# A change to a kernel

A Trainium2 kernel in raw Bass. Each change is traced through the code before it is run; then its result is given, and at the end why.

## The inputs

From the reference program:

~~~python
D_MODEL = 1024
BATCH = 1
SEQ = 1024
DEPTH = 1
MIX_WIDTH = D_MODEL
SGU_WIDTH = MIX_WIDTH // 2
SGU_GROUPS = 8
SGU_GROUP_DIM = SGU_WIDTH // SGU_GROUPS
CHUNK = 128
DIFF_WIDTH = MIX_WIDTH - SGU_WIDTH
DIFF_HEADS = 4
DIFF_HEAD_DIM = DIFF_WIDTH // (2 * DIFF_HEADS)
DIFF_V_DIM = 2 * DIFF_HEAD_DIM
Q_BLOCK = 128
REL_BUCKETS = 32
REL_MAX_DIST = 128
PEER_HEADS = 8
PEER_N_KEYS = 128
PEER_EXPERTS = PEER_N_KEYS * PEER_N_KEYS
PEER_TOPK = 16
PEER_KEY_DIM = 256
PEER_HALF = PEER_KEY_DIM // 2
PEER_TOKEN_BLOCK = 128
IN_COLS = 2 * SGU_WIDTH + 3 * DIFF_WIDTH
N_ADA = 6
EPS = 1e-6
kernel_name = "hybrid_sgu_diffattn_peer_block"
_drawn_inputs = setup_inputs
def setup_inputs(seed: int = 0) -> dict:
    key = jax.random.key(seed)
    ks = jax.random.split(key, 20)
    f32 = jnp.float32
    D = D_MODEL
    nrm = lambda k, shape, s: jax.random.normal(k, shape, f32) * s
    return {
        "x": nrm(ks[0], (BATCH, SEQ, D), 1.0),
        "c": nrm(ks[1], (BATCH, D), 1.0),
        "w_ada": nrm(ks[2], (DEPTH, D, N_ADA * D), 0.5 * D ** -0.5),
        "b_ada": nrm(ks[3], (DEPTH, N_ADA * D), 0.01),
        "norm_g": 1.0 + nrm(ks[4], (DEPTH, 4, D), 0.05),
        "w_in": nrm(ks[5], (DEPTH, D, IN_COLS), D ** -0.5),
        "sgu_ln_g": 1.0 + nrm(ks[6], (DEPTH, SGU_WIDTH), 0.05),
        "sgu_ln_b": nrm(ks[7], (DEPTH, SGU_WIDTH), 0.01),
        "sgu_w": nrm(ks[8], (DEPTH, SGU_GROUPS, CHUNK, CHUNK), CHUNK ** -0.5),
        "sgu_b": 1.0 + nrm(ks[9], (DEPTH, SGU_GROUPS, CHUNK), 0.1),
        "diff_lambda": nrm(ks[10], (DEPTH, 4, DIFF_HEAD_DIM), 0.1),
        "diff_subln_g": 1.0 + nrm(ks[11], (DEPTH, DIFF_V_DIM), 0.05),
        "rel_bias": nrm(ks[12], (REL_BUCKETS, DIFF_HEADS), 0.5),
        "w_out": nrm(ks[13], (DEPTH, MIX_WIDTH, D), MIX_WIDTH ** -0.5),
        "peer_w_query": nrm(ks[14], (DEPTH, D, PEER_HEADS * PEER_KEY_DIM), D ** -0.5),
        "peer_sub_keys": nrm(ks[15], (DEPTH, PEER_HEADS, 2, PEER_N_KEYS, PEER_HALF), PEER_HALF ** -0.5),
        "peer_u": nrm(ks[16], (DEPTH, PEER_EXPERTS, D), D ** -0.5),
        "peer_v": nrm(ks[17], (DEPTH, PEER_EXPERTS, D), D ** -0.5),
    }
def setup_inputs(seed=0):
    import zlib
    import numpy as np
    out = dict(_drawn_inputs(seed))
    spreads = {}
    factors = {'sgu_ln_b': 5.417}
    for name, (base, spread) in spreads.items():
        noise = np.random.default_rng([zlib.crc32(name.encode()), seed]).standard_normal(out[name].shape)
        drawn = base * np.exp(spread * noise) if base else spread * noise
        out[name] = __import__('jax').numpy.asarray(drawn.astype(out[name].dtype))
    for name, factor in factors.items():
        out[name] = (out[name] * factor).astype(out[name].dtype)
    return out
~~~

## The kernel

This version passes the check below. Parts that the changes do not touch are left out, as marked.

~~~python
import math
import concourse.bass as bass
from concourse import mybir
from contextlib import ExitStack
import numpy as np
F32 = mybir.dt.float32
F32R = mybir.dt.float32r
U32 = mybir.dt.uint32
I32 = mybir.dt.int32
ALU = mybir.AluOpType
ACT = mybir.ActivationFunctionType
AX = mybir.AxisListType
P = 128
D = 1024
DC = D // P
S = 1024
TT = S // P
HALF = 512
HEADS = 8
TOPK = 16
NKEY = 128
HC = 2 * HEADS
ETILES = NKEY
# ... lines 24 to 28 left out
NG = 3
# ... lines 30 to 33 left out
NBUF = 4
PICKS = HEADS * TOPK
# ... lines 36 to 39 left out
class Rows:
    STEPS = 2 * NG * PICKS
    U_STEPS = NG * PICKS
    def __init__(self, nc, ctx, h_rows, u_rows, v_rows):
# ... lines 44 to 46 left out
        self.buf = sb("fetched", [P, NBUF, D])
# ... lines 48 to 51 left out
        self.fetched = [sem(f"fetched{i}") for i in range(NBUF)]
        self.consumed, self.gelu_done, self.coef_done = sem("row_consumed"), sem("row_gelu"), sem("row_coef")
# ... lines 54 to 56 left out
    def fetch(self, pool, nc, n):
        table, tile, k = self.step(n)
        if table == 0 and k % TOPK == 0:
            pool.wait_ge(self.index_ready[tile], k // TOPK + 1)
        if n >= NBUF:
            pool.wait_ge(self.consumed, n - NBUF + 1)
        rows = (self.u_rows, self.v_rows)[table]
        nc.gpsimd.indirect_dma_start(self.buf[:, n % NBUF], None, rows,
                                     bass.IndirectOffsetOnAxis(ap=self.at[:, tile, k:k + 1], axis=0)).then_inc(self.fetched[n % NBUF], 16)
# ... lines 66 to 68 left out
    def use(self, dve, nc, n, total=None):
# ... lines 70 to 74 left out
        dve.wait_ge(self.fetched[n % NBUF], 16 * (n // NBUF + 1))
        if n:
            dve.wait_ge(self.consumed, n)
        row, pick = self.buf[:, n % NBUF], self.act[:, tile, k:k + 1]
# ... lines 79 to 86 left out
def row_schedule():
    per_slot = [2] * 16 + [2, 3] * 32 + [4] * 16 + [4, 3] * 16
    done, steps, gelu_at = HEAD_STEPS * HEADS, [], None
    for e, want in enumerate(per_slot):
        if done < Rows.U_STEPS:
            want = min(want, Rows.U_STEPS - done)
# ... lines 93 to 112 left out
def route_and_up(nc, h_hi, h_lo, stage, columns, ident, cols, keys_t, v_cols, v_in, a_in, g_raw, g_in, scores, act_d, gate_d, rows):
    with ExitStack() as ctx:
# ... lines 115 to 122 left out
        g_buf = sb("g_buf", [P, ETILES, GBLK])
# ... lines 124 to 164 left out
        last_n = NQ + ETILES - 1
        steps, in_up, gelu_at = row_schedule()
# ... lines 167 to 171 left out
        def _(sp):
# ... lines 173 to 196 left out
            for e in range(ETILES):
# ... lines 198 to 210 left out
            sp.wait_ge(lo_done, NQ + ETILES)
            for b in range(2):
                sp.dma_start(stage[:, (2 + b) * D:(3 + b) * D], v_cols[b]).then_inc(v_in[b], 16)
            for b in range(2):
                sp.wait_ge(res_out[b], 16 * ETILES // 2)
# ... lines 216 to 218 left out
        def _(act):
# ... lines 220 to 266 left out
            for e in range(ETILES):
# ... lines 268 to 270 left out
                if e == 2:
                    act.wait_ge(tile_routed, 1)
                    nc.scalar.activation(rows.gate[:], rows.gate[:], ACT.Exp).then_inc(exp_done, 1)
# ... lines 274 to 277 left out
                if e == gelu_at:
                    rows.gelu(act, nc)
# ... lines 280 to 363 left out
        def _(pool):
# ... lines 365 to 367 left out
            for n in range(in_up + NBUF):
                rows.fetch(pool, nc, n)
        @block.vector
        def _(dve):
            ch = Chain(dve, dve_step)
            def lo(n):
                dve.wait_ge(hi_done, n + 1)
                nc.vector.tensor_tensor(c_lo[:, n % 2], raw[:, n % 2], c_hi[:, n % 2].bitcast(F32), ALU.subtract).then_inc(lo_done, 1)
            def route(sc, idx_out, shifted_out):
# ... lines 377 to 407 left out
                ch.done(nc.vector.tensor_scalar(shifted_out, best[:], best[:, 0:1], None, ALU.subtract))
# ... lines 409 to 423 left out
            def row_head(tile, u):
                at = slice(u * TOPK, u * TOPK + TOPK)
                head = route([sc_out[:, c, tile] for c in range(2)], idx[:, :, at], rows.gate[:, tile, at])
                next(head)
                next(head)
                nc.vector.scalar_tensor_tensor(out=rows.at[:, tile, at], in0=idx[:, 1, at], scalar=float(NKEY), in1=idx[:, 0, at],
                                               op0=ALU.mult, op1=ALU.add).then_inc(rows.index_ready[tile], 1)
                dve.wait_ge(rows.index_ready[tile], u + 1)
            for u in range(HEADS):
# ... lines 433 to 440 left out
                for n in range(HEAD_STEPS * u, HEAD_STEPS * u + HEAD_STEPS):
                    rows.use(dve, nc, n)
# ... lines 443 to 455 left out
                ch.done(nc.vector.tensor_copy(rt[:, 0:2], idx[:]))
                normalise(rt[:, 2].rearrange("p (h k) -> p h k", h=HEADS), expd[:], HEADS)
                dve.sem_inc(gates_done, 1)
            def copy_turned(r):
                dve.wait_ge(turned, r + 1)
                if r >= 1:
                    dve.wait_ge(p_ready, 16 * r)
                    dve.wait_ge(q_ready, 16 * r)
                ch.done(nc.vector.tensor_copy(idx_t[:], ps_s[:, 1, 0:2]))
                ch.done(nc.vector.tensor_copy(gate_t[:], ps_s[:, 1, 2]))
                ch.done(nc.vector.tensor_scalar(minus_gate_t[:], ps_s[:, 1, 2], -1.0, None, ALU.mult))
                ch.sync()
                dve.sem_inc(turn_copied, 1)
            def first_hots(g):
                if g >= 2:
                    dve.wait_ge(g_done, g - 1)
                t0 = GT * (g % 16)
                nc.vector.tensor_tensor(first_hot[:, g % 2], iota[:].unsqueeze(1).to_broadcast([P, GT, NKEY]),
                                        idx_t[:, 0, t0:t0 + GT].unsqueeze(2).to_broadcast([P, GT, NKEY]), ALU.is_equal).then_inc(q_ready, 1)
            head = None
            for e in range(ETILES):
                if e >= 2 and e + NQ + 1 <= last_n:
                    lo(e + NQ + 1)
                r = e // 16 - 1
                if e % 16 == LAG - 17 and 0 <= r < ND:
                    copy_turned(r)
                if 0 <= e - LAG + 1 < GROUPS:
                    first_hots(e - LAG + 1)
                if e // 16 < ND:
                    if e % 2 == 0:
                        i = e // 2
                        at = slice(i % HEADS * TOPK, i % HEADS * TOPK + TOPK)
                        dve.wait_ge(sc_loaded[i % 2], 16 * (i // 2 + 1))
                        head = route([sc_in[:, i % 2, c] for c in range(2)], idx[:, :, at], shifted[:, at])
                    next(head)
                    if e % 16 == 15:
                        dve.sem_inc(tile_routed, 1)
                if e % 16 == 0 and 0 <= r < ND:
                    finish_gates(r)
                for n in range(*steps[e]):
                    rows.use(dve, nc, n)
                if e == 4:
                    dve.wait_ge(exp_done, 1)
                    gates = rows.gate[:].rearrange("p g (h k) -> p (g h) k", k=TOPK)
                    normalise(gates, gates, NG * HEADS)
                if e % 4 == 3:
                    ch.reset()
GROUP = 4
NGROUP = ETILES // GROUP
def gate_parts(gate_d, m):
    n = TD // GBLK // GROUP
    for i in range(GROUP):
        b = slice(n * i, n * i + n)
        yield b, gate_d[b, :, bass.ds(GROUP * m, GROUP), :].rearrange("b p j t -> p b (j t)")
def down_and_finish(nc, stage, act_d, gate_d, v_cols, v_in, a_in, g_raw, g_in, x_mid, gain, out, rows):
    with ExitStack() as ctx:
        sb = lambda n, s, d=F32: ctx.enter_context(nc.sbuf_tensor(n, s, d))
        sem = lambda n: ctx.enter_context(nc.semaphore(n))
        a_raw = stage[:, 0:2 * TD].rearrange("p (b t) -> p b t", b=2)
        x_rows = stage[:, 0:2 * D].rearrange("p (b n) -> p b n", b=2)
        v_raw = stage[:, 2 * D:4 * D].rearrange("p (b n) -> p b n", b=2)
        v_hi = sb("v_hi", [P, 2, GROUP, D], F32R)
        v_lo = sb("v_lo", [P, 2, GROUP, D], F32R)
        c_hi = sb("coef_hi", [P, 2, GROUP, TD], F32R)
        c_lo = sb("coef_lo", [P, 2, GROUP, TD], F32R)
        acc = sb("acc", [P, ND, D])
        row_sum = sb("row_sum", [P, NG, D])
        gained = rows.buf[:, 0:2]
        ss = sb("y_ss", [P, TT])
        rs = sb("y_rs", [P, TT])
        rr = sb("y_rr", [P, TT])
        eps = sb("y_eps", [P, 1])
        ps = ctx.enter_context(nc.psum_tensor("ps_y", [P, 4, 2, HALF], F32))
        coef, coef_hi, coef_lo = sem("coef"), sem("coef_hi_done"), sem("coef_lo_done")
        vhi_done, vlo_done = sem("vhi_done"), sem("vlo_done")
        group_mm, turn_mm, held_mm, turn_added = sem("group_mm"), sem("turn_mm"), sem("held_mm"), sem("turn_added")
        eps_ready = sem("y_eps_ready")
        x_in = [sem("x_in0"), sem("x_in1")]
        sq_done, root_done, inv_done, out_ready = sem("sq_done"), sem("root_done"), sem("inv_done"), sem("out_ready")
        stored = sem("stored")
# ... lines 536 to 541 stand in the diff
        flat = lambda d: slot(d).rearrange("p a b -> p (a b)")
        is_held = lambda t: NG <= t < NG + HELD
        summed = lambda t: row_sum[:, t] if t < NG else flat(t - NG) if is_held(t) else acc[:, t - NG]
        result = lambda t: row_sum[:, t] if t < NG else acc[:, t - NG]
        block = ctx.enter_context(nc.Block())
        @block.sync
        def _(sp):
            def gates_in(m, p, j):
                if j == 0 and not (isinstance(m, int) and m < 1):
                    sp.wait_ge(coef, GROUP * m)
                b, src = list(gate_parts(gate_d, m + 1))[j]
                sp.dma_start(g_raw[1 - p][:, b].rearrange("p b j t -> p b (j t)"), src).then_inc(g_in[1 - p], 16)
            def load(m, j):
                e = GROUP * m + j
                b = j % 2
                if isinstance(m, int) and m == 0 and j < 2:
                    return
                sp.wait_ge(coef_lo, e - 1)
                sp.dma_start(a_raw[:, b], act_d[bass.ds(e, 1)].rearrange("o p t -> (o p) t")).then_inc(a_in[b], 16)
                sp.wait_ge(vlo_done, e - 1)
                sp.dma_start(v_raw[:, b], v_cols[bass.ds(e, 1)].rearrange("o p d -> (o p) d")).then_inc(v_in[b], 16)
            def group(m, p, last=False):
                for j in range(GROUP):
                    load(m, j)
                    if not last:
                        gates_in(m, p, j)
            sp.wait_ge(rows.consumed, Rows.U_STEPS)
            group(0, 0)
            group(1, 1)
            with loop(nc, sp, 1, NGROUP // 2 - 1) as w:
                group(2 * w, 0)
                group(2 * w + 1, 1)
            group(NGROUP - 2, 0)
            group(NGROUP - 1, 1, last=True)
            for i, t in enumerate(final):
                if i >= 2:
                    sp.wait_ge(out_ready, i - 1)
                else:
                    sp.wait_ge(coef_lo, ETILES)
                sp.dma_start(x_rows[:, i % 2], x_mid[t * P:t * P + P]).then_inc(x_in[i % 2], 16)
                if i >= 1:
                    sp.wait_ge(out_ready, i)
                    sp.dma_start(out[final[i - 1] * P:final[i - 1] * P + P], result(final[i - 1])).then_inc(stored, 16)
            sp.wait_ge(out_ready, TT)
            sp.dma_start(out[final[-1] * P:final[-1] * P + P], result(final[-1])).then_inc(stored, 16)
            sp.wait_ge(stored, 16 * TT)
        @block.scalar
        def _(act):
            def split(m, p, j):
                b = j % 2
                act.wait_ge(v_in[b], 16 * (2 * m + j // 2 + 1))
                if not (isinstance(m, int) and m < 2):
                    act.wait_ge(group_mm, m - 1)
                nc.scalar.activation(v_hi[:, p, j], v_raw[:, b], ACT.Copy).then_inc(vhi_done, 1)
                act.wait_ge(coef, GROUP * m + j + 1)
                nc.scalar.activation(c_hi[:, p, j], a_raw[:, b], ACT.Copy).then_inc(coef_hi, 1)
            def two(w):
                for p in range(2):
                    for j in range(GROUP):
                        split(2 * w + p, p, j)
            if gelu_at is None:
                rows.gelu(act, nc)
            two(0)
            with loop(nc, act, 1, NGROUP // 2) as w:
                two(w)
            act.wait_ge(eps_ready, 1)
            for i, t in enumerate(final):
                if t < NG:
                    act.wait_ge(rows.consumed, Rows.STEPS)
                elif is_held(t):
                    act.wait_ge(held_mm, t - NG + 1)
                else:
                    act.wait_ge(turn_added, turns * (NGROUP - 1) + t - NG - HELD + 1)
                if i >= 2:
                    act.wait_ge(sq_done, i - 1)
                nc.scalar.activation(v_raw[:, i % 2], summed(t), ACT.Square, accum_out=ss[:, t:t + 1]).then_inc(sq_done, 1)
                act.wait_ge(sq_done, i + 1)
                nc.scalar.activation(rs[:, t:t + 1], ss[:, t:t + 1], ACT.Sqrt, bias=eps[:], scale=1.0 / D).then_inc(root_done, 1)
        @block.tensor
        def _(pe):
            def products(d, p, j, opens, closes):
                for i, (c, v) in enumerate(((c_hi, v_hi), (c_hi, v_lo), (c_lo, v_hi))):
                    for half in range(2):
                        mm = pe.matmul(slot(d)[:, half], c[:, p, j, d * P:d * P + P], v[:, p, j, half * HALF:half * HALF + HALF],
                                       start=opens and j == 0 and i == 0, stop=closes and j == GROUP - 1 and i == 2)
                return mm
            def tile(m, p, d, first=False, last=False):
                if d >= HELD:
                    if not (isinstance(m, int) and m == 0 and d == HELD):
                        pe.wait_ge(turn_added, turns * m + d - HELD)
                    for j in range(GROUP):
                        mm = products(d, p, j, True, True)
                    mm.then_inc(turn_mm, 1)
                    return
                for j in range(GROUP):
                    mm = products(d, p, j, first, last)
                if last:
                    mm.then_inc(held_mm, 1)
                elif d == tile_order[-1]:
                    mm.then_inc(group_mm, 1)
            def group(m, p, last=False):
                pe.wait_ge(coef_lo, GROUP * m + GROUP)
                pe.wait_ge(vlo_done, GROUP * m + GROUP)
                for d in tile_order:
                    tile(m, p, d, last=last)
            at_once = [HELD, 0, 1] if turns else tile_order
            for j in range(GROUP):
                pe.wait_ge(coef_lo, j + 1)
                pe.wait_ge(vlo_done, j + 1)
                for d in at_once:
                    mm = products(d, 0, j, True, d >= HELD)
                    if j == GROUP - 1 and d >= HELD:
                        mm.then_inc(turn_mm, 1)
            if turns:
                tile(0, 0, HELD + 1)
                tile(0, 0, 2, first=True)
            else:
                mm.then_inc(group_mm, 1)
            with loop(nc, pe, 0, NGROUP // 2 - 1) as w:
                group(2 * w + 1, 1)
                group(2 * w + 2, 0)
            group(NGROUP - 1, 1, last=True)
        @block.vector
        def _(dve):
            nc.vector.memset(eps[:], EPS).then_inc(eps_ready, 1)
            def add(m, i):
                d = HELD + i
                dve.wait_ge(turn_mm, turns * m + i + 1)
                if m == 0:
                    nc.vector.tensor_copy(acc[:, d], flat(d)).then_inc(turn_added, 1)
                    return
                dve.wait_ge(turn_added, turns * (m - 1) + i + 1)
                nc.vector.tensor_tensor(acc[:, d], flat(d), acc[:, d], ALU.add).then_inc(turn_added, 1)
            def use(n):
                rows.use(dve, nc, n, row_sum)
            def product(m, p, j, i=None):
                b = j % 2
                e = GROUP * m + j
                if j == 0:
                    dve.wait_ge(g_in[p], 16 * GROUP * (m // 2 + 1))
                dve.wait_ge(a_in[b], 16 * (2 * m + j // 2 + 1))
                a = a_raw[:, b].rearrange("p (k t) -> p k t", t=GBLK)
# ... lines 684 to 691 stand in the diff
                nc.vector.tensor_tensor(c_lo[:, p, j], a_raw[:, b], c_hi[:, p, j].bitcast(F32), ALU.subtract).then_inc(coef_lo, 1)
# ... lines 693 to 700 stand in the diff
                    product(m + 1, (m + 1) % 2, j, done if pair else None)
                    done += 2 * pair
                    if j % 2 == 0 and j // 2 < turns:
                        add(m, j // 2)
                    while done < due(m, j):
                        use(done)
                        done += 1
            for i, t in enumerate(final):
                if t < NG:
                    dve.wait_ge(rows.consumed, Rows.STEPS)
                elif is_held(t):
                    dve.wait_ge(sq_done, i + 1)
                else:
                    add(NGROUP - 1, t - NG - HELD)
                    dve.wait_ge(turn_added, turns * (NGROUP - 1) + t - NG - HELD + 1)
                if i >= 2:
                    dve.wait_ge(out_ready, i - 1)
                nc.vector.tensor_tensor(gained[:, i % 2], summed(t), gain[:], ALU.mult).then_inc(dve_step, 1)
                dve.wait_ge(root_done, i + 1)
                nc.vector.reciprocal(rr[:, t:t + 1], rs[:, t:t + 1]).then_inc(inv_done, 1)
                dve.wait_ge(inv_done, i + 1)
                dve.wait_ge(dve_step, i + 1)
                dve.wait_ge(x_in[i % 2], 16 * (i // 2 + 1))
                nc.vector.scalar_tensor_tensor(out=result(t), in0=gained[:, i % 2], scalar=rr[:, t:t + 1], in1=x_rows[:, i % 2],
# ... lines 725 to 732 stand in the diff
VD = 128
NADA = 6
NW = 4
NL = 3
LAM_INIT = 0.8 - 0.6 * math.exp(-0.3 * 0)
RB = 32
RLEN = 3 * P - 1
SGU_G = 8
SW = 512
class Weights:
    def __init__(self, nc, ctx, w_in, stage):
        sb = lambda n, d=F32: ctx.enter_context(nc.sbuf_tensor(n, [P, 2, DC, COLW], d))
        sem = lambda n: ctx.enter_context(nc.semaphore(n))
        self.source = w_in
        self.raw = stage[:].rearrange("p (b k n) -> p b k n", b=2, k=DC)
        self.hi, self.lo = sb("wi_hi", F32R), sb("wi_lo", F32R)
        self.loaded = [sem("wi_in0"), sem("wi_in1")]
        self.hi_done, self.lo_done = sem("wi_hi_done"), sem("wi_lo_done")
    def load(self, sp, g):
        if g >= 2:
            sp.wait_ge(self.lo_done, g - 1)
        sp.dma_start(self.raw[:, g % 2], self.source[g]).then_inc(self.loaded[g % 2], 16)
    def split_hi(self, nc, act, g):
        act.wait_ge(self.loaded[g % 2], 16 * (g // 2 + 1))
        nc.scalar.activation(self.hi[:, g % 2], self.raw[:, g % 2], ACT.Copy).then_inc(self.hi_done, 1)
    def split_lo(self, nc, dve, g):
        dve.wait_ge(self.hi_done, g + 1)
        nc.vector.tensor_tensor(self.lo[:, g % 2], self.raw[:, g % 2], self.hi[:, g % 2].bitcast(F32), ALU.subtract).then_inc(self.lo_done, 1)
class Columns:
    def __init__(self, nc, ctx, stage):
        sem = lambda n: ctx.enter_context(nc.semaphore(n))
        self.raw = stage[:, 2 * D:4 * D].rearrange("p (b k n) -> p b k n", b=2, k=DC)
        self.hi, self.lo = (ctx.enter_context(nc.sbuf_tensor(n, [P, 2, DC, P], F32R)) for n in ("col_hi", "col_lo"))
        self.loaded = [sem("col_in0"), sem("col_in1")]
        self.hi_done, self.lo_done = sem("col_hi_done"), sem("col_lo_done")
        self.ps = ctx.enter_context(nc.psum_tensor("ps_up", [P, 2, 2, HALF], F32))
def modulate_and_norm(nc, x, c_col, w_ada, b_ada, g_col, ident, ones, c_silu, x_t, mod_cols, gain1, gain2, w, z_t, z_n):
    with ExitStack() as ctx:
        sb = lambda n, s, d=F32: ctx.enter_context(nc.sbuf_tensor(n, s, d))
        sems = []
        def sem(n):
            sems.append(ctx.enter_context(nc.semaphore("f1_" + n)))
            return sems[-1]
        wbuf, xs = z_t[:, 0:NW], z_n
        modb = (gain1, gain2)
        squares = w.raw[:, 0, 0:D // COLW].rearrange("p k n -> p (k n)")
        bias = w.raw[:, 1].rearrange("p (i k) n -> p i (k n)", i=2)
        c_wide = sb("c_silu_wide", [P, DC, P])
        gcol = sb("g_col_s", [P, 4, DC])
        craw = sb("c_raw", [P, DC])
        ssq = sb("ssq", [P, TT])
        root = sb("x_root", [P, TT])
        inv = sb("x_inv", [P, TT])
        eps = sb("eps_f1", [P, 1])
        ps_m = ctx.enter_context(nc.psum_tensor("ps_m", [P, 2, HALF], F32))
        ps_c = ctx.enter_context(nc.psum_tensor("ps_c", [P, DC, P], F32))
        ps_x = ctx.enter_context(nc.psum_tensor("ps_x", [P, 2, DC, P], F32))
        c_in, g_in, b_in = sem("c_in"), sem("g_in"), sem("b_in")
        w_ld = [sem(f"w_in{i}") for i in range(NW)]
        x_ld = [sem(f"x_in{i}") for i in range(TT)]
        ready, silu_done, wide_done, ident_done = sem("ready"), sem("silu"), sem("wide"), sem("ident")
        chunk_used, mod_mm, mod_done, cols_mm, cols_done = map(sem, "chunk_used mod_mm mod_done cols_mm cols_done".split())
        sq_done, rt_done, inv_done, scaled, x_turned, x_copied = map(sem, "sq rt inv scaled turned copied".split())
        block = ctx.enter_context(nc.Block())
        @block.sync
        def _(sp):
            sp.dma_start(craw[:], c_col).then_inc(c_in, 16)
            for n in range(2 * DC):
                if n >= NW:
                    sp.wait_ge(chunk_used, n - NW + 1)
                sp.dma_start(wbuf[:, n % NW], w_ada[n // DC, n % DC]).then_inc(w_ld[n % NW], 16)
                if n == NW:
                    sp.dma_start(bias.rearrange("p a b -> p (a b)"), b_ada[0:1, 0:2 * D].to_broadcast([P, 2 * D])).then_inc(b_in, 16)
                    sp.dma_start(gcol[:], g_col).then_inc(g_in, 16)
            sp.wait_ge(sq_done, TT)
            w.load(sp, 0)
        @block.scalar
        def _(act):
            for t in range(TT):
                act.dma_start(xs[:, t], x[t * P:t * P + P]).then_inc(x_ld[t], 16)
# ... lines 813 to 897 left out
def in_project(nc, w, w_ada, b_ada, norm_g, g_col, ident, ones, c_silu, x_t, mod_cols, gain1, gain2, h_hi, h_lo, z_t, z_n, sgu_ln, spent):
    with ExitStack() as ctx:
        sb = lambda n, s, d=F32: ctx.enter_context(nc.sbuf_tensor(n, s, d))
        sem = lambda n: ctx.enter_context(nc.semaphore("f2_" + n))
        NG = 10
# ... lines 903 to 925 left out
        def _(sp):
# ... lines 927 to 932 left out
            def rows(r):
# ... lines 934 to 942 left out
            rows(0)
# ... lines 944 to 951 left out
            rows(1)
# ... lines 953 to 955 left out
            rows(2)
            rows(3)
# ... lines 958 to 1047 left out
        def _(dve):
            dve.sem_inc(mod_done, 1)
            def h_lo_part(k):
                dve.wait_ge(h_hid, k + 1)
                nc.vector.tensor_tensor(h_lo[:, k], x_t[:, k], h_hi[:, k].bitcast(F32), ALU.subtract).then_inc(h_lod, 1)
# ... lines 1053 to 1110 left out
            for t in range(TT):
                ch.done(nc.vector.tensor_scalar(z_n[:, t, 0:SW], z_n[:, t, 0:SW], mv[:, t, 0:1], lni[:, t:t + 1],
                                                ALU.subtract, ALU.mult))
# ... lines 1114 to 1119 left out
def mix(nc, z_t, z_n, stage, sgu_wt, sgu_b, lam_p, subln_col, rel_bias, bucket_hot, tbl_d, ident, cat_hi, cat_lo, w_out, wo_ld):
    with ExitStack() as ctx:
# ... lines 1122 to 1174 left out
        def _(sp):
# ... lines 1176 to 1184 left out
            rows = logit_row[:, 0:HEADS_A * HALF].rearrange("p (h m) -> p h m", h=HEADS_A)
            sp.dma_start(tbl_d.rearrange("h p m -> p h m"), rows[:, :, 0:RLEN]).then_inc(tb_st, 16)
# ... lines 1187 to 1337 left out
        def _(dve):
# ... lines 1339 to 1347 left out
            ch.done(nc.vector.scalar_tensor_tensor(out=neglam[:], in0=lame[:, 1:2], scalar=-LAM_INIT, in1=lame[:, 0:1],
                                                   op0=ALU.add, op1=ALU.subtract))
# ... lines 1350 to 1360 left out
            def mixed_lo(c):
                a = att[:, c % 2, 0:SW].rearrange("p (g t) -> p g t", g=4)
                dve.wait_ge(sgu_hi, c + 1)
                nc.vector.tensor_tensor(cat_lo[:, 0:4, c * P:c * P + P], a, cat_hi[:, 0:4, c * P:c * P + P].bitcast(F32),
                                        ALU.subtract).then_inc(sgu_lo, 1)
# ... lines 1366 to 1439 left out
            for t in range(TT):
# ... lines 1441 to 1443 left out
                nc.vector.scalar_tensor_tensor(out=cat_lo[:, 4:8, t * P:t * P + P],
                                               in0=ps_l[:, t % 2, 0:SW].rearrange("p (g t) -> p g t", g=4), scalar=sgs[:],
                                               in1=cat_hi[:, 4:8, t * P:t * P + P].bitcast(F32),
                                               op0=ALU.mult, op1=ALU.subtract).then_inc(o_lo, 1)
def out_project_and_norm(nc, x, w_out, h_hi, h_lo, mod_cols, gain1, ident, stage, wo_ld, cols, columns, x_mid, h_rows):
    with ExitStack() as ctx:
# ... lines 1450 to 1467 left out
        back_mm, rows_done = sem("back"), sem("rows")
# ... lines 1469 to 1579 left out
        def _(dve):
            nc.vector.memset(eps[:], EPS).then_inc(ready, 1)
            for k in range(DC):
                dve.wait_ge(w_hid, k + 1)
                nc.vector.tensor_tensor(w_lo[:, k], raw[:, k % 2], w_hi[:, k].bitcast(F32), ALU.subtract).then_inc(w_lod, 1)
# ... lines 1585 to 1606 left out
            def modulated(t):
# ... lines 1608 to 1615 left out
                nc.vector.tensor_tensor(h_lo[:, :, t * P:t * P + P], hf[:, t % 2], h_hi[:, :, t * P:t * P + P].bitcast(F32),
                                        ALU.subtract).then_inc(lo_done, 1)
            for t in range(TT):
# ... lines 1619 to 1622 left out
                if t == 3:
                    for n in range(2):
                        dve.wait_ge(columns.hi_done, n + 1)
                        nc.vector.tensor_tensor(columns.lo[:, n], columns.raw[:, n], columns.hi[:, n].bitcast(F32),
                                                ALU.subtract).then_inc(columns.lo_done, 1)
            modulated(TT - 1)
def layout(d):
# ... lines 1630 to 1632 left out
    rows = [0, 1, 2, 5, 3, 4]
    L["w_ada"] = d["w_ada"][0].reshape(DC, P, NADA, D).transpose(2, 0, 1, 3)[rows]
    L["b_ada"] = d["b_ada"].reshape(1, NADA, D)[:, rows].reshape(1, NADA * D)
# ... lines 1636 to 1651 left out
    cols = np.empty((NQ + ETILES, P, DC, P), d["peer_u"].dtype)
    cols[:NQ] = d["peer_w_query"][0].reshape(DC, P, NQ, P).transpose(2, 1, 0, 3)
    cols[NQ:] = d["peer_u"][0].reshape(P, ETILES, DC, P).transpose(1, 3, 2, 0)
    L["cols"] = cols
    L["u_rows"] = d["peer_u"][0].reshape(P, ETILES, D).transpose(1, 0, 2).reshape(ETILES * P, D)
    L["keys_t"] = d["peer_sub_keys"][0].transpose(3, 0, 1, 2).reshape(P, HC, NKEY)
    L["v_cols"] = d["peer_v"][0].reshape(P, ETILES, D).transpose(1, 0, 2)
    return {k: np.ascontiguousarray(v) for k, v in L.items()}
def build(nc, t, scratch="Internal"):
# ... lines 1661 to 1664 left out
    act_d = dram("expert_act", (ETILES, P, TD))
    gate_d = dram("expert_gate", (TD // GBLK, P, ETILES, GBLK))
    with ExitStack() as ctx:
# ... lines 1668 to 1671 left out
        stage = sb("stage", [P, 4 * D])
        with ExitStack() as inner:
# ... lines 1674 to 1692 left out
            g_size = TD * GROUP
# ... lines 1694 to 1697 left out
            g_raw = [g[:, 0:g_size].rearrange("p (b j t) -> p b j t", j=GROUP, t=GBLK) for g in (g_first, h_rows_gates)]
            g_in = [ctx.enter_context(nc.semaphore(n)) for n in ("g_in0", "g_in1")]
            rows = Rows(nc, ctx, h_rows, t["u_rows"], t["v_cols"].rearrange("j p d -> (j p) d"))
            route_and_up(nc, h_hi, h_lo, stage, columns, ident, t["cols"], t["keys_t"], t["v_cols"], v_in, a_in, g_raw, g_in, scores, act_d, gate_d, rows)
        down_and_finish(nc, stage, act_d, gate_d, t["v_cols"], v_in, a_in, g_raw, g_in, x_mid, gain2, t["out"], rows)
# ... lines 1703 to 1712 left out
~~~

## The check

Each version is built for the chip and then run in the instruction-level simulator with its race detector on. The run must end, and the outputs must be finite and agree with the reference within bounds. A version can fail by a data race, a semaphore race, a deadlock, NaN or inf, wrong values, a read of memory that it has not written, or a refusal by the build. The simulator fills memory that was never written with NaN and refuses most reads of bytes that still belong to an earlier tile. The race detector takes semaphore waits and drains, with what follows from them, as order. Queue order serves between TensorE's matmuls and transposes, except in the row-tile case below; on another engine it does not order a compute instruction's write after an earlier compute instruction's read, whatever the distance. It also counts as data races, when nothing orders them, two engines on one PSUM bank and 32-partition quadrant, reads included; two matmuls from different row tiles of one tiling mode into one bank and quadrant; and two Pool instructions in which different Q7 cores both read or both write the same 16 partitions, the cores being counted from each operand's start partition. A wait on an engine's compute instruction covers its earlier compute instructions. Most reads of SBUF or PSUM bytes last written under another tensor's name are refused, padding included.

## Change 1, to the kernel above

~~~diff
--- before.py
+++ after.py
@@ -536,6 +536,8 @@
         dve_step = sem("dve_step_b")
         in_up, gelu_at = row_schedule()[1:]
         turns = ND - HELD
+        def due(m, j):
+            return in_up + (Rows.STEPS - in_up) * (GROUP * m + j + 1) // (GROUP * NGROUP - GROUP)
         tile_order = {0: [0, 1, 2, 3], 2: [HELD, 0, HELD + 1, 1, 2]}[turns]
         final = list(range(NG)) + [NG + d for d in tile_order]
         slot = lambda d: ps[:, min(d, HELD)]
@@ -684,8 +686,6 @@
                 nc.vector.tensor_tensor(a, a, g_raw[p][:, :, j], ALU.mult).then_inc(coef, 1)
                 if i is not None:
                     use(i)
-                dve.wait_ge(vhi_done, e + 1)
-                nc.vector.tensor_tensor(v_lo[:, p, j], v_raw[:, b], v_hi[:, p, j].bitcast(F32), ALU.subtract).then_inc(vlo_done, 1)
                 if i is not None:
                     use(i + 1)
                 dve.wait_ge(coef_hi, e + 1)
@@ -693,8 +693,6 @@
             for j in range(GROUP):
                 product(0, 0, j)
             done = in_up
-            def due(m, j):
-                return in_up + (Rows.STEPS - in_up) * (GROUP * m + j + 1) // (GROUP * NGROUP - GROUP)
             for m in range(NGROUP - 1):
                 for j in range(GROUP):
                     pair = done + 2 <= due(m, j)
@@ -725,8 +723,22 @@
                                                op0=ALU.mult, op1=ALU.add).then_inc(out_ready, 1)
         @block.gpsimd
         def _(pool):
-            for n in range(in_up + NBUF, Rows.STEPS):
-                rows.fetch(pool, nc, n)
+            def v_low(e):
+                b, p, j = e % 2, e // GROUP % 2, e % GROUP
+                pool.wait_ge(vhi_done, e + 1)
+                nc.gpsimd.tensor_tensor(v_lo[:, p, j], v_raw[:, b], v_hi[:, p, j].bitcast(F32), ALU.subtract).then_inc(vlo_done, 1)
+            for e in range(GROUP):
+                v_low(e)
+            fetched = in_up + NBUF
+            for q in range(ETILES - GROUP):
+                until = min(Rows.STEPS, NBUF + due(q // GROUP, q % GROUP))
+                while fetched < until - 2:
+                    rows.fetch(pool, nc, fetched)
+                    fetched += 1
+                v_low(q + GROUP)
+                while fetched < until:
+                    rows.fetch(pool, nc, fetched)
+                    fetched += 1
 COLW = 256
 HEADS_A = 4
 DH = 64
~~~

### Trace

1. The hunks, in order.
- Hunk 1: `due(m, j)` moves from the DVE body to the scope of `down_and_finish`, after `in_up` is set. The formula is unchanged.
- Hunk 2: DVE's `product` loses `dve.wait_ge(vhi_done, e + 1)` and the subtraction that writes `v_lo[:, p, j]`, reads `v_raw[:, b]` and `v_hi[:, p, j]`, and increments `vlo_done`.
- Hunk 3: the old `due` inside the DVE body is dropped.
- Hunk 4: the Pool body gains `v_low(e)`, the same subtraction with the same wait and increment. Its fetches of `rows.buf` are now interleaved with 128 such calls.

2. Legality of the new operands. `v_raw` is F32 in `stage`, `v_hi` is F32R bitcast to F32, and `v_lo` is F32R; all are in SBUF and all use 128 partitions. The Trainium skill's GPSIMD page bars Pool from PSUM and gives elementwise `tensor_tensor` as an ordinary, slower operation. No operand here is in PSUM. No allocation changes.

3. Index arithmetic of `v_low`. e=0 gives b=0, p=0, j=0. e=5 gives b=1, p=1, j=1. e=127 gives b=1, p=127//4%2=31%2=1, j=3. ACT's `split(m, p, j)` uses b=j%2, and since GROUP is 4, e%2 equals j%2. The first loop covers e=0..3, and q=0..123 covers e=4..127, so `vlo_done` reaches 128. Pool is now its only incrementer, which leaves its counts unambiguous.

4. Does Pool overwrite `v_lo[:, p, j]` while PE still reads it for group m-2? ACT runs `act.wait_ge(group_mm, m - 1)` before writing `v_hi` for group m. Group 0 brings `group_mm` to 1, and group m-2 brings it to m-1, on the last tile in order. Pool's `pool.wait_ge(vhi_done, e + 1)` inherits that wait. For e=8 (m=2) it needs `group_mm` ≥ 1, so group 0 is finished. This write is ordered.

5. Does the next load overwrite `v_raw[:, b]` under Pool's read? SP runs `sp.wait_ge(vlo_done, e - 1)` before loading e. For e=4 that is 3, which means v_low(0..2) are complete, and slot 0 was last read by v_low(2). For e=127 it is 126, and slot 1 was last read by v_low(125). These loads are closed.

6. Can the interleave deadlock? In trip q DVE consumes rows up to `due(q)`. Before v_low(q+4) Pool issues fetches up to index `due(q)+1`, the last of which needs `consumed` ≥ `due(q)-2`. The number of rows per trip is R/124 with R=STEPS-in_up and STEPS=2·3·128=768. `per_slot` sums to 32+160+64+112=368, so if the unseen lines do not lower it, in_up is at least 368 plus the head steps, R is below 400, and a trip has 3 or 4 rows. With 4 rows, the needed count is `done+2`.

7. Both uses of the pair, `use(i)` and `use(i + 1)`, stand before `dve.wait_ge(coef_hi, e + 1)` and after the `coef` increment. They need nothing from v_low(q+4). ACT's v_hi(q+4) needs c_hi(q+3), hence `coef` ≥ q+4, which came from the preceding trip. PE group m-2 needs `vlo_done` 4(m-2)+4, already given by earlier calls, and `turn_added` from add(m-3). No cycle appears. At the start, v_low(2) needs SP to pass `rows.consumed ≥ 384`, and `route_and_up` has already issued fetches up to in_up+4, so it can proceed.

8. The removed block took a DVE ordering with it. `v_raw` is used once more at the end: ACT's `nc.scalar.activation(v_raw[:, i % 2], summed(t), ACT.Square, ...)` writes it as scratch. Which wait puts that write after the last reads by `v_low(126)` (slot 0) and `v_low(127)` (slot 1)? `final` begins with 0, 1, 2, all below NG=3, so ACT waits only on `act.wait_ge(rows.consumed, Rows.STEPS)`. Before the change DVE had performed both subtractions before its last consume, so that wait covered them.

9. Is Pool's read reachable through `consumed` now? The last consume rests on `fetched` from the last gather. Where does that gather lie in Pool's stream? due(30,2)=STEPS-ceil(R/124). For R up to 496 this is at least 764, and adding NBUF=4 gives at least 768. So at q=122 `until` is 768: fetches run to index 765 before v_low(126), then 766 and 767 after it. At q=123 nothing is left to fetch, and v_low(127) is Pool's last instruction. No DMA follows it, so `fetched` cannot carry it.

10. Could another chain carry v_low(127)? DVE's product(31, 1, 3) waits on `a_in` and `coef_hi`, neither of which comes from Pool. DVE's add(30, i) waits on `turn_mm` of group 30, whose PE wait is `vlo_done` ≥ 124, covering v_low(0..123) only. SP's last `vlo_done` wait is 126, for load 127, which covers v_low(0..125). ACT v_hi(127) sees that load through `v_in`, so again only up to v_low(125). PE does wait for `vlo_done` ≥ 128 in group 31, but ACT meets that through `held_mm` or `turn_added` only from i=3 on.

11. ACT i=1 writes `v_raw[:, 1]`, with no `sq_done` wait since i<2, after only `consumed` and ACT's own `sq_done`. Pool's v_low(127) reads those same 4 KiB per partition. The write and the read are on two engines with no order between them. For slot 0, v_low(126) precedes fetches 766 and 767 in the queue, but issuing a DMA is not completion of earlier Pool work. The Pool page says completion gates only what waits on the instruction's semaphore, so i=0 is doubtful as well.

12. Remaining places. `gained` aliases `rows.buf[:, 0:2]`, and DVE writes it after `consumed` reaches STEPS, when all gathers have landed. `x_rows` uses `stage[:, 0:2*D]`, which Pool never touches. `c_lo` is still written by DVE under its old waits.

13. Weighing. The indices, buffer rotation and progress hold. The unordered pair is ACT's Square scratch write into `v_raw[:, 1]` against Pool's read in v_low(127), with v_low(126) likely too. It is missing on every schedule, since the detector goes by semaphore order and not by timing. The forecast is a data race near the end of `down_and_finish`. That v_low(127) is Pool's last instruction rests on in_up being at least 272, which the printed `per_slot` supports.

Verdict before the run: it fails with a data race (chance of passing: 6 in 100).

### Result

The version failed with a data race.

~~~text
RaceCondition: Single-core race (core 0)
WRITE(stage) without proper synchronization with prior op READ(stage) which is Pool instruction #905, but this WRITE is only synchronized with Pool instructions through #901.
Prior Instruction I-21374 :  PL TensorTensor wait:S[vhi_done]>=127 out=[dt.float32r@v_lo_set+6144:[[8192, 128], [1, 1024]]] in=[dt.float32@stage_set+2048:[[4096, 128], [1, 1024]], dt.float32@v_hi_set+6144:[[8192, 128], [1, 1024]]] op=AluOpType.subtract  update:S[vlo_done]++1
Current Instruction I-17075 : ACT Activation wait:S[row_consumed]>=768 out=[dt.float32@stage_set+2048:[[4096, 128], [1, 1024]], dt.float32@y_ss_set:[[8, 128], [1, 1]]] in=[dt.float32@row_sum_set:[[3072, 128], [1, 1024]], 0, 1, 0] func=ActivationFunctionType.Square  update:S[sq_done]++1
~~~

## Trying a fix

Steps 8 to 11 found this. ACT's Square at `stage` offset 2048 with `row_consumed` ≥ 768 is i=0; Pool #905, with `vhi_done` ≥ 127 and `v_lo` offset 6144, is `v_low(126)`. Synchronization stops at Pool #901. One wait for `vlo_done` ≥ ETILES covers both slots.

~~~diff
--- before.py
+++ after.py
@@ -608,4 +608,5 @@
                 two(w)
             act.wait_ge(eps_ready, 1)
+            act.wait_ge(vlo_done, ETILES)
             for i, t in enumerate(final):
                 if t < NG:
~~~

ACT will write either `v_raw` slot only after all 128 `v_low` calls, so i=0 and i=1 are both closed. Pool alone increments `vlo_done`, and its last call needs only `vhi_done` ≥ 128, which ACT has supplied before this wait, so no cycle arises. No memory or semaphore is added. Earlier reuse of `v_lo` and `v_raw` already has waits. The remaining risk is a later race hidden by this one, which seems small. Chance of passing: 93 in 100.

The patched version passed the check.

The run confirms that the added wait leaves no reported fault; the patched version was not run on a chip. The patch cures both slots and keeps the subtraction on Pool. For i=0 a count of 127 would do, since slot 0 is last read by `v_low(126)`; a safe overlap given up is that of the first Square with `v_low(127)`. The try's "needs only `vhi_done` ≥ 128" passes over Pool's queue: `v_low(127)` also stands behind the fetch of row 767, which waits for `consumed` ≥ 764. DVE reaches that count without any of ACT's Squares, so there is still no cycle. The printed lines show no other place to mend.

## Why change 1 failed

The race detector takes semaphore waits, with what follows from them, as order, and a wait on an engine's compute instruction covers that instruction and the engine's earlier compute instructions, not its later ones. Here the last gathers' `fetched` shows that their data landed, not that `v_low(126)` finished.

Before the change DVE did these reads ahead of its last consume, so `consumed` covered them.

The Trainium skill's overview page calls unsynchronised access by two engines to the same memory a real hazard, so a chip is exposed: a Square result could enter `v_lo`.

The trace in hindsight. Steps 8 to 11 decided it: they found the scratch write and showed that the `vlo_done` knowledge reaching ACT stops at `v_low(125)`.

Step 7's "so it can proceed" needs in_up ≥ 384, which the printed sum 368 does not show. It follows instead from the first version having passed: there `product(0, 0, 2)` already waited for a load behind SP's `rows.consumed` wait, before any row use in that block.

Step 7's "`turn_added` from add(m-3)" is incomplete. With two turns, PE's tile HELD + 1 of group m-2 waits for 2(m-2)+1, which add(m-2, 0) gives. DVE runs that add in loop round m-2, before the `v_low` calls of group m are due, so there is still no cycle.

Step 6's "a trip has 3 or 4 rows" rests on left-out lines. With in_up ≥ 384, R is at most 384 and a trip has at most 4 rows, which is all that the argument about progress needs; no printed line gives the lower end.

Step 11 left i=0 "doubtful"; the message settles it by naming slot 0. It does not name the slot 1 pair with `v_low(127)`, which follows from the same lines.

To carry over. When a buffer's read moves to another engine, find every later reuse of that buffer, scratch outputs included, and check that its wait reaches the completion of the new engine's last read, or of a later compute instruction on that engine; a completed gather issued after that read on Pool did not count here.
